# A change to a kernel

A Trainium2 kernel in raw Bass for eight cores. Each change is traced through the code before it is run; then its result is given, and at the end why.

## The inputs

From the reference program:

~~~python
D_MODEL = 1024
BATCH = 2
SEQ = 16384
DEPTH = 2
DEC_BATCH = 8
DEC_SEQ = 16
PAST_LEN = 1024
CHUNK = 64
WINDOW = 128
N_WIN_CHUNKS = WINDOW // CHUNK
HEAD_DIM = 64
N_Q_HEADS = 8
N_KV_HEADS = 2
GROUP = N_Q_HEADS // N_KV_HEADS
ATTN_WIDTH = N_Q_HEADS * HEAD_DIM
KV_WIDTH = N_KV_HEADS * HEAD_DIM
POOL_WINDOWS = (2, 4, 8, 16)
N_POOL_GROUPS = 4
POOL_WIDTH = 512
POOL_GROUP_DIM = POOL_WIDTH // N_POOL_GROUPS
POOL_MAXW = max(POOL_WINDOWS)
POOL_HIST = POOL_MAXW - 1
N_BRANCHES = 2
IN_WIDTH = ATTN_WIDTH + 2 * KV_WIDTH + POOL_WIDTH + N_BRANCHES * D_MODEL
D_FF = 2816
CONV_WIDTH = 3
CONV_HIST = CONV_WIDTH - 1
EPS = 1e-6
NEG_INF = -1e30
kernel_name = "hybrid_streaming_swa_pool_convffn_step"
def setup_inputs(seed: int = 0) -> dict:
    key = jax.random.key(seed)
    ks = jax.random.split(key, 24)
    def nrm(k, shape, scale):
        return jax.random.normal(k, shape, jnp.float32) * scale
    return {
        'x_prompt': nrm(ks[0], (BATCH, SEQ, D_MODEL), 1.0),
        'x_sample': nrm(ks[1], (DEC_BATCH, DEC_SEQ, D_MODEL), 1.0),
        'cache_k': nrm(ks[2], (DEPTH, DEC_BATCH, WINDOW, N_KV_HEADS, HEAD_DIM), 1.0),
        'cache_v': nrm(ks[3], (DEPTH, DEC_BATCH, WINDOW, N_KV_HEADS, HEAD_DIM), 1.0),
        'state_pool': nrm(ks[4], (DEPTH, DEC_BATCH, POOL_HIST, POOL_WIDTH), 1.0),
        'state_conv': nrm(ks[5], (DEPTH, DEC_BATCH, CONV_HIST, 2 * D_FF), 1.0),
        'norm_mix': 1.0 + nrm(ks[6], (DEPTH, D_MODEL), 0.05),
        'w_in': nrm(ks[7], (DEPTH, D_MODEL, IN_WIDTH), D_MODEL ** -0.5),
        'q_norm': 1.0 + nrm(ks[8], (DEPTH, HEAD_DIM), 0.05),
        'k_norm': 1.0 + nrm(ks[9], (DEPTH, HEAD_DIM), 0.05),
        'sinks': nrm(ks[10], (DEPTH, N_Q_HEADS), 1.0),
        'w_pool': nrm(ks[11], (DEPTH, N_POOL_GROUPS, POOL_GROUP_DIM, POOL_GROUP_DIM), POOL_GROUP_DIM ** -0.5),
        'pool_scale': 1.0 + nrm(ks[12], (DEPTH, POOL_WIDTH), 0.05),
        'w_br_attn': nrm(ks[13], (DEPTH, ATTN_WIDTH, D_MODEL), ATTN_WIDTH ** -0.5),
        'w_br_pool': nrm(ks[14], (DEPTH, POOL_WIDTH, D_MODEL), POOL_WIDTH ** -0.5),
        'gate_bias': nrm(ks[15], (DEPTH, N_BRANCHES, D_MODEL), 0.01),
        'w_out': nrm(ks[16], (DEPTH, D_MODEL, D_MODEL), D_MODEL ** -0.5),
        'norm_ffn': 1.0 + nrm(ks[17], (DEPTH, D_MODEL), 0.05),
        'w_up': nrm(ks[18], (DEPTH, D_MODEL, 2 * D_FF), D_MODEL ** -0.5),
        'conv_w': nrm(ks[19], (DEPTH, CONV_WIDTH, 2 * D_FF), CONV_WIDTH ** -0.5),
        'conv_b': nrm(ks[20], (DEPTH, 2 * D_FF), 0.01),
        'w_down': nrm(ks[21], (DEPTH, D_FF, D_MODEL), D_FF ** -0.5),
    }
~~~

## The kernel

This version passes the check below. Parts that the changes do not touch are left out, as marked.

~~~python
from contextlib import ExitStack
import numpy as np
import concourse.bass as bass
import concourse.mybir as mybir
from concourse.bass_utils import run_bass_kernel_spmd
F32 = mybir.dt.float32
BF16 = mybir.dt.bfloat16
ACTF = mybir.ActivationFunctionType
ALU = mybir.AluOpType
NCORES = 8
D = 1024
KT = 8
OWN = 4096
HALO = 384
TS = 16
TP = HALO + OWN
TT = TP + TS
EPS = 1e-6
DFF = 2816
NCH = 44
NJ = 22
PVL = 222
NXS = 4
NFG = 9
FW = 480
N0 = HALO + TS
NE = 194 + TS
MIX_UNITS = [("kv", 2048), ("q", 4096), ("pin", 4096), ("eg0", 4096), ("eg1", 4096), ("eg2", 4096), ("eg3", 4096),
             ("bra", 4096), ("brp", 4096), ("out0", 4096), ("out1", 4096)]
FFN_UNITS = [(f"up{f}", 4096) for f in range(11)] + [(f"dn{u}", 4096 if u < 5 else 2048) for u in range(6)]
UNITS = MIX_UNITS + FFN_UNITS
SIZE = dict(UNITS)
NU = len(UNITS)
UIDX = {n: i for i, (n, _) in enumerate(UNITS)}
OFF_G = [0, 8]
OFF_GB = 16
OFF_PS = 32
OFF_CW = [36, 80, 124]
OFF_CB = 168
OFF_GQ = 212
OFF_GK = 213
OFF_SK = 214
class Banks:
    def __init__(self, n=8):
        self.n = n
        self.clock = 0
        self.rel = {b: b - n for b in range(n)}
        self.busy = set()
        self.old = {}
    def get(self):
        b = min((b for b in range(self.n) if b not in self.busy), key=lambda x: self.rel[x])
        self.busy.add(b)
        return b
    def pair(self):
        c = [b for b in range(0, self.n, 2) if b not in self.busy and b + 1 not in self.busy]
        if not c:
            c = [b for b in range(self.n - 1) if b not in self.busy and b + 1 not in self.busy]
        b = min(c, key=lambda x: max(self.rel[x], self.rel[x + 1]))
        self.busy |= {b, b + 1}
        return b
    def put(self, *bs):
        for b in bs:
            self.clock += 1
            self.busy.discard(b)
            self.rel[b] = self.clock
# ... lines 66 to 122 left out
class Slots:
    def __init__(self):
        self.n = 0
        self.ends = {}
    def take(self, ended_by, slot=None):
        if slot is None:
            slot = self.n % NXS
            self.n += 1
        prev = self.ends.get(slot)
        self.ends[slot] = (f"xs{slot}", ended_by) if ended_by[0] == "st" else ("dve_xn", ended_by)
        return slot, prev
def order_of_work(mg, fg, nm):
    sl = Slots()
    out = []
    add = out.append
    ncast = [0]
    def cast():
        if ncast[0] < len(CASTS):
            add(("cast", ncast[0]))
            ncast[0] += 1
    def load(J, p, slot=None):
        J.slot[p], prev = sl.take((J.k, 2 * p + 1), slot)
        add(("load", J, p, prev))
    def rload(g, p, slot=None):
        g.slot[p], prev = sl.take(("st", g.k, p), slot)
        add(("rload", g, p, prev))
    def loads(J):
        for p in range(4):
            load(J, p)
    def scales(J):
        add(("root", J))
        for p in range(4):
            add(("scale", J, p))
    def projections(G, pooled=True):
        vs = [("v", G, t) for t in list(range(len(G.tiles))) + (["s"] if G.samp else [])]
        def p(j):
            return [("pin", G, j), ("win", G, j)] if pooled else []
        def d(j):
            return [("dT", G, j)] if pooled else []
        def q(c):
            return [("qk", G, c), ("sq", G, c)]
        return [q("k") + ([] if pooled else vs), p(3) + q(0) + [("rms", G, "k")], p(2) + q(1) + [("rms", G, 0)], p(1) + q(2) + [("rms", G, 1)] + d(3),
                q(3) + [("rms", G, 2)] + p(0), (vs[:2] if pooled else []) + [("rms", G, 3)] + (vs[2:] if pooled else []), d(2) + d(1) + d(0)
                + ([("pins", G)] if G.samp else []) + [("state", G)]]
    def att(G):
        n = len(G.att)
        steps = [[] for _ in range(2 * n + 1)]
        for a in range(n):
            steps[2 * a].append(("S", G, a))
            steps[2 * a + 1].append(("PV", G, a))
            steps[2 * a + 2].insert(0, ("T", G, a))
        return steps
    def att_close(*Gs):
        A = [(G, a) for G in Gs for a in range(len(G.att))]
        steps = []
        for i in range(len(A) + 2):
            steps.append(([("T",) + A[i - 2]] if 0 <= i - 2 < len(A) else []) + ([("PV",) + A[i - 1]] if 0 <= i - 1 < len(A) else [])
                         + ([("S",) + A[i]] if i < len(A) else []))
        return steps
    def att_wide(*Gs):
        A = [(G, a) for G in Gs for a in range(len(G.att))]
        steps = [[] for _ in range(2 * len(A) + 2)]
        for i, t in enumerate(A):
            steps[2 * i].append(("S",) + t)
            steps[2 * i + 2].insert(0, ("PV",) + t)
            steps[2 * i + 3].append(("T",) + t)
        return steps
    def mixer(l, i, steps):
        G, last = mg[l][i], i == 8
        job = nm[l, "f", 0] if last else nm[l, "m", i + 2] if l <= i <= 6 else None
        steps = list(steps)
        if last:
            for n in ("up0", "up1", "up2"):
                add(("wload", l, n))
        if job is not None:
            loads(job)
        for m in range(KT):
            add(("E", G, m))
            if steps:
                out.extend(steps.pop(0))
            if m in (1, 3, 5) and 1 <= i <= 7:
                cast()
            if job is not None:
                if 1 <= m <= 4:
                    add(("stat", job, m - 1))
                if m == 5:
                    add(("fold2", job))
                if m == 6:
                    add(("fold3", job))
            if last and m in (1, 3, 5):
                add(("wload", l, f"up{(m + 5) // 2}"))
                add(("wload", l, f"up{(m + 11) // 2}"))
        if last:
            add(("wload", l, "up9"))
            add(("wload", l, "up10"))
        if job is not None:
            scales(job)
        for p in range(4):
            rload(G, p)
        add(("F", G, 0, 0))
        while steps:
            out.extend(steps.pop(0))
        add(("F", G, 0, 1))
        for c in range(4):
            add(("Fx", G, c))
        add(("F", G, 1, 0))
        for c in range(4, 8):
            add(("Fx", G, c))
    def ffn_up(l, g, mid):
        for j in range(NJ):
            add(("up", g, j, 0))
            add(("up", g, j, 1))
            if j > 0:
                add(("gelu", g, j - 1))
            mid(j)
        add(("gelu", g, NJ - 1))
        if g.last or g.samp:
            add(("cstate", g))
    def ffn_down(l, g, job):
        add(("dn", g, 0, 0, 16))
        if job is not None:
            scales(job)
        for c in range(1, 4):
            add(("dn", g, c, 0, 16))
        for c in range(4):
            add(("dn", g, c, 16, NJ))
        for p in range(4):
            rload(g, p)
        for c in range(4):
            add(("dnx", g, c))
        for c in range(4, 8):
            add(("dn", g, c, 0, NJ))
        for c in range(4, 8):
            add(("dnx", g, c))
    def head():
        G0, G1, G2 = mg[0][0:3]
        n0, n1, n2 = (nm[0, "m", i] for i in range(3))
        for p in range(4):
            add(("x2k", n0, p))
        scales(n0)
        add(("xe", G0))
        for p in range(4):
            add(("x2k", n1, p))
        out.extend([("qk", G0, "k"), ("root", n1), ("sq", G0, "k"), ("scale", n1, 0)])
        out.extend([("v", G0, t) for t in (0, 1, 2, "s")])
        out.extend([("scale", n1, 1), ("scale", n1, 2), ("rms", G0, "k")])
        for c in range(4):
            out.extend([("qk", G0, c), ("sq", G0, c)] + ([("rms", G0, c - 1)] if c else []))
        out.extend([("scale", n1, 3), ("qk", G1, "k"), ("sq", G1, "k"), ("rms", G0, 3), ("v", G1, 0), ("v", G1, 1), ("rms", G1, "k"),
                    ("v", G1, 2), ("v", G1, 3), ("wpt", 0)])
        steps = att_wide(G0)
        def piece(*stages):
            out.extend(stages)
            if steps:
                out.extend(steps.pop(0))
        piece(("qk", G1, 0), ("sq", G1, 0))
        piece(("pin", G0, 3), ("win", G0, 3), ("pin", G0, 2), ("win", G0, 2))
        add(("rms", G1, 0))
        piece(("qk", G1, 1), ("sq", G1, 1))
        add(("dT", G0, 3))
        piece(("pin", G0, 1), ("win", G0, 1), ("pin", G0, 0), ("win", G0, 0))
        out.extend([("rms", G1, 1), ("dT", G0, 2)])
        piece(("qk", G1, 2), ("sq", G1, 2))
        add(("dT", G0, 1))
        piece(("pin", G1, 3), ("win", G1, 3))
        out.extend([("rms", G1, 2), ("dT", G0, 0)])
        piece(("qk", G1, 3), ("sq", G1, 3))
        piece(("pin", G1, 2), ("win", G1, 2))
        out.extend([("rms", G1, 3), ("pins", G0), ("state", G0), ("dT", G1, 3)])
        steps = att_wide(G1)
        piece(("pin", G1, 1), ("win", G1, 1))
        add(("pin", G1, 0))
        for f in range(4):
            add(("fold", 0, f))
        add(("win", G1, 0))
        steps = steps[1:]
        for j in (2, 1, 0):
            steps[6 - 2 * j] = steps[6 - 2 * j] + [("dT", G1, j)]
        return steps
    def change():
        g = fg[0][8]
        G0, G1, G2 = mg[1][0:3]
        n0, n1, n2 = (nm[1, "m", i] for i in range(3))
        def mid(j):
            if j == 0:
                loads(n1)
            if 1 <= j <= 4:
                add(("stat", n1, j - 1))
            if j == 6:
                add(("fold2", n1))
            if j == 7:
                add(("fold3", n1))
            if j == 8:
                scales(n1)
            if j == 10:
                loads(n0)
            if j in (11, 13, 15, 17):
                add(("stat", n0, (j - 11) // 2))
            if j == 18:
                add(("fold2", n0))
            if j == 19:
                add(("fold3", n0))
            if j in (3, 5, 7):
                add(("wload", 1, {3: "kv", 5: "q", 7: "pin"}[j]))
            if j == 13:
                add(("exp", 1))
        ffn_up(0, g, mid)
        add(("tables", 1))
        scales(n0)
        load(n2, 0, 4)
        load(n2, 1, 5)
        for p in projections(G1, False):
            out.extend(p)
        for c in range(4):
            add(("dn", g, c, 0, NJ))
        rload(g, 0, 0)
        rload(g, 1, 1)
        load(n2, 2, 2)
        load(n2, 3, 3)
        for c in range(4):
            add(("dnx", g, c))
        add(("xe", G0))
        for p in projections(G0):
            out.extend(p)
        for p in range(4):
            if p < 3:
                add(("pin", G1, 3 - p))
            add(("stat", n2, p))
        add(("wpt", 1))
        steps = att_close(G0, G1)
        for c in range(4, 8):
            add(("dn", g, c, 0, 11))
            out.extend(steps.pop(0))
            if c == 4:
                add(("fold2", n2))
            if c == 5:
                rload(g, 2, 0)
                rload(g, 3, 1)
            if c == 6:
                add(("fold3", n2))
                out.extend([("win", G1, 3), ("win", G1, 2), ("win", G1, 1)])
            add(("dn", g, c, 11, NJ))
        for c in range(4, 8):
            add(("dnx", g, c))
        scales(n2)
        for n in ("eg0", "brp", "bra", "eg1", "out0", "eg2", "eg3", "out1"):
            add(("wload", 1, n))
        add(("dT", G1, 3))
        *parts, rest = projections(G2)
        for p in parts:
            if p[0][0:2] == ("pin", G2):
                if p[0][2] == 3:
                    out.extend([("dT", G1, 2), ("pin", G1, 0), ("win", G1, 0)])
                if p[0][2] == 2:
                    add(("dT", G1, 1))
                if p[0][2] == 1:
                    add(("dT", G1, 0))
            out.extend(p)
            if steps:
                out.extend(steps.pop(0))
        while steps:
            out.extend(steps.pop(0))
        for f in range(4):
            add(("fold", 1, f))
        out.extend(rest)
    for l in range(2):
        begun = head() if l == 0 else []
        for i in range(9):
            steps = begun if i == 0 else att(mg[l][i + 1]) if i < 8 else []
            mixer(l, i, steps)
            if l <= i <= 6:
                for p in projections(mg[l][i + 2]):
                    out.extend(p)
        add(("corr", l))
        for g in fg[l]:
            if l == 0 and g.last:
                change()
                continue
            job = None if g.last else nm[l, "f", g.i + 1]
            def mid(j):
                if g.i == 0 and j % 2 == 0 and j >= 10:
                    add(("wload", l, f"dn{j // 2 - 5}"))
                if l == 0 and g.i > 0 and j in (2, 6, 10):
                    cast()
                if job is not None:
                    if j == 9:
                        loads(job)
                    if j in (11, 13, 15, 17):
                        add(("stat", job, (j - 11) // 2))
                    if j == 18:
                        add(("fold2", job))
                    if j == 20:
                        add(("fold3", job))
            ffn_up(l, g, mid)
            ffn_down(l, g, job)
    return out
CASTS = [(0, n) for n, _ in FFN_UNITS] + [(1, n) for n, _ in UNITS]
BASE = 16512
END = 229344
def build(marks, final):
    nc = bass.Bass("TRN2", target_bir_lowering=False)
    def din(name, shape, dt=F32):
        return nc.dram_tensor(name, list(shape), dt, kind="ExternalInput").ap()
    def dout(name, shape, dt=F32):
        return nc.dram_tensor(name, list(shape), dt, kind="ExternalOutput").ap()
    xT = din("xT", [KT, 128, TT])
    x0p = din("x0p", [4, 128, 2, N0])
    wun = din("wun", [2 * NU, 128, 4096])
    wpt_d = din("wpt", [2, 128, 512])
    pvec = din("pvec", [128, 2 * PVL])
    expA_d = din("expA", [128, 8, 128])
    expB_d = din("expB", [128, 8, 128])
    invc_d = din("invc", [128, 4, 16])
    ident_d = din("ident", [128, 128])
    hv_d = din("hv", [128, 1])
    ckT_d = din("ckT", [2, 128, 128])
    cktm_d = din("cktm", [2, 128, 128])
    cv_d = din("cv", [2, 128, 2, 64])
    sph_d = din("sph", [2, 128, 4, 16])
    scT_d = din("scT", [2, 128, NCH, 2])
    yT_o = dout("yT", [KT, 128, OWN + TS])
    kTo_o = dout("kTo", [2, 128, 128])
    vo_o = dout("vo", [2, 128, 128])
    po_o = dout("po", [2, 128, 4, 16])
    co_o = dout("co", [2, 128, NCH, 2])
    kTs_o = dout("kTs", [2, 128, TS])
    kcp_o = dout("kcp", [2, 128 - TS, 128])
    vs_o = dout("vs", [2, 128, 128])
    ps_o = dout("pso", [2, 128, 4, 16])
    cs_o = dout("cso", [2, 128, NCH, 2])
    xm = [nc.dram_tensor(f"xm{l}", [KT, 128, TT], F32, kind="Internal").ap() for l in range(2)]
    x1 = nc.dram_tensor("x1", [KT, 128, TT], F32, kind="Internal").ap()
    wb = nc.dram_tensor("wb", [2 * NU, 128, 4096], BF16, kind="Internal").ap()
    with ExitStack() as es:
        off = {}
        def tile(name, shape, dt, at_):
            n = (int(np.prod(shape[1:])) * (4 if dt == F32 else 2) + 31) // 32 * 32
            off[name] = (at_, at_ + n)
            assert at_ + n <= END, name
            return nc.alloc_sbuf_tensor_at(name, list(shape), dt, offset=at_)
        top = [BASE]
        def sb(name, shape, dt):
            t = tile(name, shape, dt, top[0])
            top[0] = off[name][1]
            return t
        pv = sb("pv", [128, 2 * PVL], F32)
        hgb = sb("hgb", [128, 32], F32)
        esink = sb("esink", [128, 16], F32)
        epst = sb("epst", [128, 1], F32)
# ... lines 472 to 488 left out
        def mixw(n):
            wt[n] = sb("w_" + n, [128, SIZE[n]], BF16)
        mixw("kv")
        mixw("q")
        mixw("pin")
        xn1 = sb("xn1", [128, KT, 512], BF16)
        dT1 = sb("dT1", [128, 4, 512], BF16)
        aT1 = sb("aT1", [128, 4, 512], BF16)
        expAB = [sb(f"exp{i}", [128, 8, 128], F32) for i in range(2)]
        PT = [sb(f"PT{i}", [128, 2, 1024], BF16) for i in range(2)]
        pinb = [sb(f"pinb{i}", [128, 528], F32) for i in range(3)]
        win = [sb(f"win{i}", [128, 528], F32) for i in range(2)]
        atok = [sb(f"atok{i}", [128, 512], BF16) for i in range(2)]
        kT = [sb(f"kT{i}", [128, 512], BF16) for i in range(2)]
# ... lines 503 to 535 left out
        M = off["mixT"][0]
# ... lines 537 to 556 left out
        psb = es.enter_context(nc.psum_tensor("psb", [128, 8, 512], F32))
        def pvc(l, o, n=1):
            return pv[:, l * PVL + o: l * PVL + o + n]
        def wv(n, k):
            return wt[n][:, 0:SIZE[n]].rearrange("p (k c) -> p k c", k=k)
        mg = [mixer_groups(l) for l in range(2)]
        fg = [ffn_groups(l) for l in range(2)]
        xn, aT, dT = [xn0, xn1], [aT0, aT1], [dT0, dT1]
        for l in range(2):
            for g in mg[l]:
# ... lines 567 to 570 left out
                g.off = g.qo = 0
                g.eA, g.eD, g.eM, g.q = aT[b], dT[b], mixT, qT
                if g.i == 0:
                    g.off = g.qo = g.C0
# ... lines 575 to 580 left out
                g.att = []
                for t, c in enumerate(g.tiles):
                    q0 = max(g.C0 - c, 0)
                    if q0 >= 128 or (g.i == 0 and t == 0):
# ... lines 585 to 596 left out
        for l in range(2):
            for g in mg[l]:
                J = nm[l, "m", g.i] = Norm()
# ... lines 600 to 602 left out
            for g in fg[l]:
                J = nm[l, "f", g.i] = Norm()
# ... lines 605 to 612 left out
        AG = order_of_work(mg, fg, nm)
        dram = {"xT": xT, "x1": x1, "xm0": xm[0], "xm1": xm[1]}
        def stored_by(src, t, n):
            if src == "xT":
                return []
            gs, segs = (mg[int(src[2])], "rsegs") if src[1] == "m" else (fg[0], "osegs")
            return [g for g in gs for (a, b, u) in (g.rsegs if segs == "rsegs" else g.osegs) if u < t + n and t < u + b - a]
        def rows(x, p, t, n):
            return x[2 * p:2 * p + 2, :, t:t + n].rearrange("k p t -> p k t")
        sems, value, bank = {}, {}, {}
        def sem(name):
            if name not in sems:
                sems[name] = es.enter_context(nc.semaphore(name))
            return sems[name]
        def up(name, key, n=1):
            value[name] = value.get(name, 0) + n
            marks[name, key] = value[name]
            return sem(name), n
        def at(name, key):
            assert not final or (name, key) in marks, (name, key)
            return sem(name), marks.get((name, key), 0)
        sq_turn = {it[1:]: i for i, it in enumerate([it for it in AG if it[0] == "sq"])}
        sq_at = list(sq_turn)
        pin_turn = {it[1:]: i for i, it in enumerate([it for it in AG if it[0] == "pin"])}
        pin_at = list(pin_turn)
        pb_at = [x for x in pin_at if x[0] is not mg[0][0]]
        pb_turn = {x: i for i, x in enumerate(pb_at)}
        def pin_tile(G, j):
            return pq0[:, j, :] if G is mg[0][0] else pinb[pb_turn[G, j] % 3]
        att_turn = {it[1:]: i for i, it in enumerate([it for it in AG if it[0] == "S"])}
        mix_turn = {it[1:]: i for i, it in enumerate([it for it in AG if it[0] == "E"])}
        mix_at = list(mix_turn)
        G0_, GL = mg[0][0], mg[0][8]
        def span_of(G, c):
            return 0 if c == "k" else G.C0
        def flat(G):
            return G.i < 2 + G.l
        PB = Banks()
        def pe(e):
            def take(key, *ended):
                b = PB.get()
                bank[key] = b
                old = PB.old.get(b)
                PB.old[b] = ended
                return b, old
            def sum_squares(J, kk):
                e.wait_ge(*at("dve_x2" if J.keep == 0 and kk % 2 else "act_x2", (J.k, kk)))
                e.matmul(out=psb[:, bank["n", J.k], J.A:J.B], lhsT=onesf[:, :], rhs=sqx[kk % 3][:, J.A:J.B],
                         start=kk == 0, stop=kk == 7).then_inc(*up("pe_x2", (J.k, kk)))
            e.wait_ge(*at("dve_const", 0))
            for it in AG:
# ... lines 664 to 682 left out
                elif k == "qk":
# ... lines 684 to 696 left out
                    X, O = (G.X, 0) if c == "k" else (G.eX, G.off)
# ... lines 698 to 705 left out
                    if c == "k" and G is G0_:
                        sum_squares(mg[0][1].J, KT - 1)
                elif k == "rms":
                    c = it[2]
                    a, s = span_of(G, c), sq_turn[G, c] % 2
                    b, old = take(("rms", G.k, c), "act_ln", (G.k, c))
                    if old:
                        e.wait_ge(*at(*old))
# ... lines 714 to 718 left out
                elif k == "v":
# ... lines 720 to 729 left out
                    PB.put(b)
                elif k == "pin":
                    j = it[2]
                    a = 0 if G.own else G.C0 - 16
                    w = wv("pin", 8)
                    name = "dve_dT" if not flat(G) else "act_pinS" if G.samp else "act_pin"
                    b, old = take(("pin", G.k, j), name, (G.k, j))
                    if old:
                        e.wait_ge(*at(*old))
# ... lines 739 to 747 left out
                    if flat(G):
                        PB.put(b)
                elif k == "dT":
                    if not flat(G):
                        PB.put(bank["pin", G.k, it[2]])
                elif k == "S":
                    a = it[2]
# ... lines 755 to 757 left out
                    if nkc == TS:
                        e.wait_ge(*at("kcache", G.l))
                    for X, (kx, nk) in enumerate(((kp, 128), (kc, nkc))):
                        b = PB.pair()
                        bank["s", G.k, a, X] = b
# ... lines 763 to 922 left out
        def act(e):
# ... lines 924 to 930 left out
            for it in AG:
# ... lines 932 to 977 left out
                elif k == "sq":
# ... lines 979 to 988 left out
                    e.activation(out=sq[n % 2][:, a:G.N], in_=psb[:, bank["qk", G.k, c], a:G.N],
                                 func=ACTF.Square).then_inc(*up("act_sq", (G.k, c)))
                elif k == "rms":
                    c = it[2]
                    a, n = span_of(G, c), sq_turn[G, c]
# ... lines 994 to 996 left out
                    r = srt[n % 2][:, a:G.N]
                    e.activation(out=r, in_=psb[:, bank["rms", G.k, c], a:G.N], func=ACTF.Ln, bias=epst[:, 0:1],
                                 scale=1.0).then_inc(*up("act_ln", (G.k, c)))
                    e.wait_ge(*at("act_ln", (G.k, c)))
                    e.activation(out=r, in_=r, func=ACTF.Exp, scale=-0.5).then_inc(*up("act_rt", (G.k, c)))
                elif k == "pin":
                    j = it[2]
                    pb, b = pin_tile(G, j), bank["pin", G.k, j]
                    if pb_turn.get((G, j), 0) >= 3:
                        P, pj = pb_at[pb_turn[G, j] - 3]
                        e.wait_ge(*at("dve_dT", (P.k, pj)))
                        e.wait_ge(*at("pool_ph", (P.k, pj)))
                    e.wait_ge(*at("pe_pin", (G.k, j)))
                    if G.own:
# ... lines 1011 to 1072 left out
                elif k == "wload":
                    l, n = it[1:]
                    i = l * NU + UIDX[n]
                    if n == "up0":
                        e.wait_ge(*at("pe_out", (mg[l][7].k, 7)))
                        e.wait_ge(*at("dve_res", (mg[l][7].k, 7)))
                        e.wait_ge(*at("pool_ph", (mg[l][8].k, 0)))
                        for st in ("st_kp", "st_ph", "st_kn", "st_pss"):
                            e.wait_ge(*at(st, l))
# ... lines 1082 to 1084 left out
                    elif n == "dn0":
                        e.wait_ge(*at("pe_out", (mg[l][8].k, 7)))
                    elif n in ("kv", "q", "pin"):
                        e.wait_ge(*at("pe_up", ("0f8", {"kv": 1, "q": 3, "pin": 5}[n], 1)))
                    elif n == "eg0":
                        e.wait_ge(*at("dve_xn", (mg[1][2].k, 3)))
# ... lines 1091 to 1104 left out
        def add_squares(e, J, p):
            for h in range(2):
                kk = 2 * p + h
                if kk == 0:
                    continue
                e.wait_ge(*at("act_x2", (J.k, kk)))
                if kk > 1:
                    e.wait_ge(*at(f"{J.adds}_x2s", (J.k, kk - 1)))
                e.tensor_tensor(out=sqx[0][:, J.A:J.B], in0=sqx[0][:, J.A:J.B], in1=sqx[1 + kk % 2][:, J.A:J.B],
                                op=ALU.add).then_inc(*up(f"{J.adds}_x2s", (J.k, kk)))
        def halves_of_sum(e, J):
            A, B = J.A, J.B
            e.wait_ge(*at("act_fold", (J.k, 1)))
            e.tensor_tensor(out=sqx[0][:, A:B], in0=sqx[0][:, A:B], in1=sqx[1][:, A:B],
                            op=ALU.add).then_inc(*up(f"{J.adds}_hl", (J.k, "sum")))
            if J in norm_before:
                e.wait_ge(*at("pe_norm", norm_before[J].k))
            e.wait_ge(*at(f"{J.adds}_hl", (J.k, "sum")))
            e.tensor_copy(out=nhl[:, 1, A:B], in_=sqx[0][:, A:B]).then_inc(*up(f"{J.adds}_hl", (J.k, "high")))
            e.wait_ge(*at(f"{J.adds}_hl", (J.k, "high")))
            e.tensor_tensor(out=nhl[:, 0, A:B], in0=sqx[0][:, A:B], in1=nhl[:, 1, A:B],
                            op=ALU.subtract).then_inc(*up(f"{J.adds}_hl", (J.k, "sub")))
        def dve(e):
# ... lines 1128 to 1135 left out
            for it in AG:
# ... lines 1137 to 1169 left out
                elif k == "rms":
                    c = it[2]
                    r, b = srt[sq_turn[G, c] % 2], bank["qk", G.k, c]
                    if c == "k" and G.i >= 3:
                        P = mg[G.l][G.i - 1]
# ... lines 1175 to 1188 left out
                elif k == "v":
# ... lines 1190 to 1192 left out
                    if t == 0 and G.i >= 3:
                        P = mg[G.l][G.i - 1]
# ... lines 1195 to 1202 left out
                    e.tensor_copy(out=dst, in_=src.rearrange("p (g d) -> p g d", g=2)).then_inc(*up("dve_v", (G.k, t)))
                elif k == "dT":
                    j = it[2]
                    n = G.N if G.own else G.PE - G.C0
                    pb, cur = pin_tile(G, j), win[win_last[G, j]]
                    src = pb[:, 16:16 + n] if flat(G) else psb[:, bank["pin", G.k, j], 0:n]
                    o = G.eD[:, j, G.C0 - G.off:G.PE - G.off]
                    e.wait_ge(*at("pool_win", (G.k, j, j)))
# ... lines 1211 to 1222 left out
                    ins.then_inc(*up("dve_dT", (G.k, j)))
                elif k == "pins":
                    e.wait_ge(*at("c_sph", G.l))
                    e.tensor_copy(out=pS0[:, :, 0:16], in_=sph[G.l][:, :, :]).then_inc(*up("dve_ph", G.k))
# ... lines 1227 to 1269 left out
                elif k == "PV":
                    a = it[2]
                    n, pi, b = G.att[a][1], att_turn[G, a] % 2, bank["pv", G.k, a]
                    O = psb[0:n, b:b + 2, 0:260].rearrange("p g (h e) -> p g h e", h=4)
# ... lines 1274 to 1355 left out
                        else:
                            ins = e.tensor_tensor(out=x, in0=psb[:, b, a:z], in1=x, op=ALU.add)
                    ins.then_inc(*up("dve_dn", (G.k, m)))
        win_first, win_last = {}, {}
        z = 0
        for (G, j) in pin_at:
            win_first[G, j] = 1 - z
            z = win_last[G, j] = (1 - z + j) % 2
        def first_load(e, n, parts=1):
            h = SIZE[n] // parts
            for i in range(parts):
                e.dma_start(out=wt[n][:, i * h:(i + 1) * h], in_=wun[UIDX[n], :, i * h:(i + 1) * h]).then_inc(*up(f"w0_{n}_{'ab'[i]}" if parts > 1 else "w0_" + n, 0, 16))
        def pool(e):
            first_load(e, "kv")
            for b in range(2):
                e.memset(Vw[b][:, :, :, 64:66], 1.0)
            e.memset(Vcache[:, :, 64:66], 1.0)
            e.memset(Vsam[:, :, 64:66], 1.0)
            e.wait_ge(*at("c_hv", 0))
            e.tensor_copy(out=Vg0[:, :, :, 64:66].rearrange("p t g e -> p (t g) e"),
                          in_=hvt[:, 0:1].unsqueeze(1).to_broadcast([128, 6, 2])).then_inc(*up("pool_ones", 0))
            e.wait_ge(*at("xst1_0", 0))
            first_load(e, "q", 2)
            first_load(e, "pin", 2)
            e.dma_start(out=ident[:], in_=ident_d).then_inc(*up("c_ident", 0, 16))
            e.dma_start(out=kcache[:], in_=ckT_d[0]).then_inc(*up("kcache", 0, 16))
            e.dma_start(out=Vcache[:, :, 0:64], in_=cv_d[0]).then_inc(*up("Vcache", 0, 16))
            for n in ("brp", "eg0", "bra", "eg1", "eg2", "eg3"):
                first_load(e, n)
            e.wait_ge(*at("dve_xn", (mg[0][1].k, 7)))
            first_load(e, "out0")
            for it in AG:
                k, G = it[0], it[1]
                if k == "load" and G.zero is not None:
                    J, p, prev = it[1:]
                    if prev:
                        e.wait_ge(*at(*prev))
                    e.memset(xs[J.slot[p]][:, :, J.zero[0]:J.zero[1]], 0.0).then_inc(*up("pool_zero", (J.k, p)))
                elif k == "stat" and G.adds == "pool":
                    add_squares(e, G, it[2])
                elif k == "fold2" and G.adds == "pool":
                    halves_of_sum(e, G)
                elif k == "win":
                    j = it[2]
                    i = pin_turn[G, j]
                    pb, n = pin_tile(G, j), G.N if G.own else G.PE - G.C0
                    if G.own:
                        P = mg[G.l][G.i - 1]
                        if pb_turn[G, j] >= 3:
                            Q, qj = pb_at[pb_turn[G, j] - 3]
                            e.wait_ge(*at("dve_dT", (Q.k, qj)))
                        e.wait_ge(*at("pool_ph", (P.k, j)))
                        e.tensor_copy(out=pb[:, 0:16], in_=phist[:, j, :]).then_inc(*up("pool_h0", (G.k, j)))
                        e.wait_ge(*at("pool_h0", (G.k, j)))
                    e.wait_ge(*at("act_pin", (G.k, j)))
                    cur, z = pb, win_first[G, j]
                    for s in range(j + 1):
                        d, lo = 1 << s, 16 - sum(1 << u for u in range(s + 1, j + 1))
                        if s == 1 and i > 0:
                            Q, qj = pin_at[i - 1]
                            e.wait_ge(*at("dve_dT", (Q.k, qj)))
                        if s == 0 and i > 1:
                            Q, qj = pin_at[i - 2]
                            e.wait_ge(*at("dve_dT", (Q.k, qj)))
                        if s == 0 and i > 0:
                            Q, qj = pin_at[i - 1]
                            e.wait_ge(*at("pool_win", (Q.k, qj, qj)))
                        if s > 0:
                            e.wait_ge(*at("pool_win", (G.k, j, s - 1)))
                        e.tensor_tensor(out=win[z][:, lo:16 + n], in0=cur[:, lo:16 + n], in1=cur[:, lo - d:16 + n - d],
                                        op=ALU.add).then_inc(*up("pool_win", (G.k, j, s)))
                        cur, z = win[z], 1 - z
                    if G.l == 1 and G.i == 0 and j == 3:
                        e.wait_ge(*at("st_ph", 0))
                    e.tensor_copy(out=phist[:, j, :], in_=pb[:, n:n + 16]).then_inc(*up("pool_ph", (G.k, j)))
                elif k == "E" and G.l == 0 and G.i == 0 and it[2] == 0:
                    e.wait_ge(*at("dve_dT", (G.k, 0)))
                    first_load(e, "out1")
                elif k == "cast":
                    n = it[1]
                    l, u = CASTS[n]
                    i = l * NU + UIDX[u]
                    if n >= 4:
                        e.wait_ge(*at(f"cast{n % 4}", CASTS[n - 4]))
                    e.dma_start(out=wb[i, :, 0:SIZE[u]], in_=wun[i, :, 0:SIZE[u]]).then_inc(*up(f"cast{n % 4}", (l, u), 16))
                elif k == "corr":
                    l = it[1]
                    w0, w1, hs = pvc(l, OFF_CW[0], NCH), pvc(l, OFF_CW[1], NCH), hists[l]
                    e.wait_ge(*at("c_hist", l))
                    e.tensor_tensor(out=corr[:, :, 0], in0=hs[:, :, 0], in1=w0, op=ALU.mult)
                    e.tensor_tensor(out=corr[:, :, 1], in0=hs[:, :, 1], in1=w0, op=ALU.mult)
                    e.tensor_tensor(out=ctmp[:, :], in0=hs[:, :, 1], in1=w1, op=ALU.mult).then_inc(*up("pool_cm", l))
                    e.wait_ge(*at("pool_cm", l))
                    e.tensor_tensor(out=corr[:, :, 0], in0=corr[:, :, 0], in1=ctmp[:, :], op=ALU.add).then_inc(*up("pool_cs", l))
                    e.wait_ge(*at("pool_cs", l))
                elif k == "up" and G.samp:
                    j, h = it[2:]
                    u = (uv if h else ug)[((G.l * NFG + G.i) * NJ + j) % 3][:, G.n + 2:G.n + 4]
                    e.wait_ge(*at("dve_tap", (G.k, j, h)))
                    e.tensor_tensor(out=u, in0=u, in1=corr[:, h * NJ + j, :], op=ALU.add).then_inc(*up("pool_corr", (G.k, j, h)))
                elif k == "gelu" and it[2] < NJ - 2:
                    j = it[2]
                    n = ((G.l * NFG + G.i) * NJ + j) % 3
                    if j == 0 and G.i > 0:
                        e.wait_ge(*at("pe_dn", (fg[G.l][G.i - 1].k, 7)))
                    if G.samp:
                        e.wait_ge(*at("pool_corr", (G.k, j, 1)))
                    e.wait_ge(*at("dve_tap", (G.k, j, 1)))
                    e.wait_ge(*at("act_gelu", (G.k, j)))
                    e.tensor_tensor(out=actT[:, j, 0:G.NN], in0=ug[n][:, 0:G.NN], in1=uv[n][:, 0:G.NN],
                                    op=ALU.mult).then_inc(*up("pool_mul", (G.k, j)))
                elif k == "tables":
                    e.wait_ge(*at("pe_up", ("0f8", NJ - 1, 1)))
                    e.dma_start(out=kcache[:], in_=ckT_d[1]).then_inc(*up("kcache", 1, 16))
                    e.dma_start(out=Vcache[:, :, 0:64], in_=cv_d[1]).then_inc(*up("Vcache", 1, 16))
                    for b in range(2):
                        e.memset(Vw[b][:, :, :, 64:66], 1.0)
                    e.memset(Vcache[:, :, 64:66], 1.0)
                    e.memset(Vsam[:, :, 64:66], 1.0)
                    e.memset(Vg0[:, 2, :, 64:66], 1.0)
                    e.tensor_copy(out=Vg0[:, 0:2, :, 64:66].rearrange("p t g e -> p (t g) e"),
                                  in_=hvt[:, 0:1].unsqueeze(1).to_broadcast([128, 4, 2])).then_inc(*up("pool_ones", 1))
        def sp(e):
            e.dma_start(out=pv[:, 0:PVL], in_=pvec[:, 0:PVL]).then_inc(*up("c_pv", 0, 16))
            e.dma_start(out=xst[0][:, 0:2, :], in_=x0p[0]).then_inc(*up("xst0_0", 0, 16))
            e.dma_start(out=xst[0][:, 4:6, :], in_=x0p[2]).then_inc(*up("xst0_2", 0, 16))
            e.dma_start(out=hvt[:], in_=hv_d).then_inc(*up("c_hv", 0, 16))
            e.dma_start(out=xst[1][:, 0:2, :], in_=rows(xT, 0, HALO, 512)).then_inc(*up("xst1_0", 0, 16))
            e.dma_start(out=xst[1][:, 4:6, :], in_=rows(xT, 2, HALO, 512)).then_inc(*up("xst1_2", 0, 16))
            e.wait_ge(*at("c_pv", 0))
            e.dma_start(out=pv[:, PVL:], in_=pvec[:, PVL:]).then_inc(*up("c_pv", 1, 16))
            e.dma_start(out=invc[:], in_=invc_d).then_inc(*up("c_invc", 0, 16))
            e.dma_start(out=wraw[:], in_=wpt_d[0]).then_inc(*up("c_wpt", 0, 16))
            e.dma_start(out=sph[0][:], in_=sph_d[0]).then_inc(*up("c_sph", 0, 16))
            e.wait_ge(*at("c_sph", 0))
            e.dma_start(out=sph[1][:], in_=sph_d[1]).then_inc(*up("c_sph", 1, 16))
            e.wait_ge(*at("w0_q_a", 0))
            for i, d in enumerate((expA_d, expB_d)):
                e.dma_start(out=expAB[i][:], in_=d).then_inc(*up(f"exp{i}", 0, 16))
            for it in AG:
                k, G = it[0], it[1]
                if k == "load":
                    J, p, prev = it[1:]
                    s = J.slot[p]
                    if J.k == "0m2" and p == 0:
                        e.wait_ge(*at("w0_eg0", 0))
                    if prev:
                        e.wait_ge(*at(*prev))
                    if s >= NXS and p == 0:
                        e.wait_ge(*at("pe_up", ("0f8", NJ - 1, 1)))
                        e.wait_ge(*at("pool_mul", ("0f8", NJ - 3)))
                        e.wait_ge(*at("dve_mul", ("0f8", NJ - 1)))
                    for (a, b, t) in J.segs:
                        for g in stored_by(J.src, t, b - a):
                            e.wait_ge(*at(f"xs{g.slot[p]}", ("st", g.k, p)))
                        e.dma_start(out=xs[s][:, :, a:b], in_=rows(dram[J.src], p, t, b - a)).then_inc(*up(f"xs{s}", ("ld", J.k, p), 16))
                elif k == "rload":
                    g, p, prev = it[1:]
                    s = g.slot[p]
                    if prev:
                        e.wait_ge(*at(*prev))
                    src, segs = ("xT" if g.l == 0 else "x1", g.rsegs) if isinstance(g, Group) else (f"xm{g.l}", g.osegs)
                    for (a, b, t) in segs:
                        for h in stored_by(src, t, b - a):
                            e.wait_ge(*at(f"xs{h.slot[p]}", ("st", h.k, p)))
                        e.dma_start(out=xs[s][:, :, a:b], in_=rows(dram[src], p, t, b - a)).then_inc(*up(f"xs{s}", ("rl", g.k, p), 16))
                elif k == "Fx" and it[2] % 2:
                    p = it[2] // 2
                    s = G.slot[p]
                    e.wait_ge(*at("dve_res", (G.k, it[2])))
                    for (a, b, t) in G.rsegs:
                        e.dma_start(out=rows(xm[G.l], p, t, b - a), in_=xs[s][:, :, a:b]).then_inc(*up(f"xs{s}", ("st", G.k, p), 16))
                elif k == "dnx":
                    m = it[2]
                    p, h = m // 2, m % 2
                    s = G.slot[p]
                    if G.l == 1 and G.last:
                        if h == 0:
                            e.wait_ge(*at("dve_dn", (G.k, m)))
                            e.dma_start(out=yT_o[m, :, G.t0 - HALO:G.t0 - HALO + G.n], in_=xs[s][:, 0, 0:G.n]).then_inc(
                                *up(f"xs{s}", ("st", G.k, p), 16))
                    elif h == 1:
                        e.wait_ge(*at("dve_dn", (G.k, m)))
                        for (a, b, t) in G.osegs:
                            o = rows(x1, p, t, b - a) if G.l == 0 else rows(yT_o, p, t - HALO, b - a)
                            e.dma_start(out=o, in_=xs[s][:, :, a:b]).then_inc(*up(f"xs{s}", ("st", G.k, p), 16))
                elif k == "state":
                    if G.samp:
                        e.wait_ge(*at("dve_qk", (G.k, "k")))
                        e.dma_start(out=kTs_o[G.l], in_=kn32s[:, :]).then_inc(*up("st_kn", G.l, 16))
                        e.wait_ge(*at("dve_pss", G.k))
                        e.dma_start(out=ps_o[G.l], in_=pss[:, :, :]).then_inc(*up("st_pss", G.l, 16))
                    if G.last:
                        e.wait_ge(*at("dve_qk", (G.k, "k")))
                        e.dma_start(out=kTo_o[G.l], in_=kn32p[:, :]).then_inc(*up("st_kp", G.l, 16))
                        e.wait_ge(*at("pool_ph", (G.k, 0)))
                        e.dma_start(out=po_o[G.l], in_=phist[:, :, :]).then_inc(*up("st_ph", G.l, 16))
                elif k == "v" and (it[2] == "s" or (G.last and it[2] == 3)):
                    t = it[2]
                    e.wait_ge(*at("dve_v", (G.k, t)))
                    o = vs_o[G.l, 128 - TS:128, :] if t == "s" else vo_o[G.l]
                    e.dma_start(out=o, in_=o32[0:TS if t == "s" else 128, :]).then_inc(*up("st_o32", (G.k, t), 16))
                elif k == "cstate":
                    if G.last:
                        e.wait_ge(*at("act_st", (G.k, NJ - 1, 1)))
                        e.dma_start(out=co_o[G.l], in_=hpo[:, :, :]).then_inc(*up("st_hp", G.l, 16))
                    else:
                        e.wait_ge(*at("act_st", (G.k, NJ - 1, 1)))
                        e.dma_start(out=cs_o[G.l], in_=hso[:, :, :]).then_inc(*up("st_hs", G.l, 16))
                elif k == "F" and G.l == 0 and G.i == 0 and it[2:] == (0, 0):
                    for l in range(2):
                        if l:
                            e.wait_ge(*at("c_hist", 0))
                        e.dma_start(out=hists[l][:], in_=scT_d[l]).then_inc(*up("c_hist", l, 16))
                        e.dma_start(out=vs_o[l, 0:128 - TS, :], in_=cv_d[l, TS:128].rearrange("s g d -> s (g d)")).then_inc(*up("st_dd", 0, 16))
                        e.dma_start(out=kcp_o[l], in_=cktm_d[l, TS:128, :]).then_inc(*up("st_dd", 0, 16))
                elif k == "exp":
                    e.wait_ge(*at("pe_up", ("0f8", 11, 1)))
                    for i, d in enumerate((expA_d, expB_d)):
                        e.dma_start(out=expAB[i][:], in_=d).then_inc(*up(f"exp{i}", 1, 16))
                elif k == "tables":
                    e.wait_ge(*at("pe_up", ("0f8", NJ - 1, 1)))
                    e.dma_start(out=wraw[:], in_=wpt_d[1]).then_inc(*up("c_wpt", 1, 16))
# ... lines 1579 to 1587 left out
def build_nc():
    marks = {}
    build(marks, False)
    return build(marks, True)
def _fm(a, k):
    C = a.shape[1]
    return np.ascontiguousarray(a.reshape(k, 128, C).transpose(1, 0, 2)).reshape(128, k * C)
def _pack_units(w_in, w_br_attn, w_br_pool, w_out, w_up, w_down):
    out = np.zeros((2 * NU, 128, 4096), np.float32)
    def put(l, n, a):
        out[l * NU + UIDX[n], :, 0:a.shape[1]] = a
    for l in range(2):
# ... lines 1600 to 1602 left out
        put(l, "q", _fm(q, 8))
        put(l, "pin", _fm(wi[:, 768:1280], 8))
        for mp in range(4):
            g0 = wi[:, 1280 + mp * 256: 1280 + (mp + 1) * 256]
# ... lines 1607 to 1636 left out
def _const_tables():
# ... lines 1638 to 1648 left out
    t = np.arange(16)
    for g, w in enumerate((2, 4, 8, 16)):
        inv_any[:, g, :] = 1.0 / w
        inv_first[:, g, :] = 1.0 / np.minimum(t + 1, w)
    return expA, expB, ident, inv_any, inv_first
_NC_CACHE = {}
def kernel(x_prompt, x_sample, cache_k, cache_v, state_pool, state_conv,
# ... lines 1656 to 1663 left out
    B = x_prompt.shape[0]
# ... lines 1665 to 1689 left out
    R = res.results
# ... lines 1691 to 1698 left out
    def kfix(a):
        return np.ascontiguousarray(a.transpose(0, 2, 1)).reshape(2, a.shape[2], 2, 64)
    def pfix(a):
        return np.ascontiguousarray(a[:, :, :, 1:16].transpose(0, 3, 2, 1)).reshape(2, 15, 512)
    def cfix(a):
        return np.ascontiguousarray(a.transpose(0, 3, 2, 1)).reshape(2, 2, NCH * 128)
# ... lines 1705 to 1717 left out
~~~

## The check

Each version is built for the chip and then run in the instruction-level simulator with its race detector on. The run must end, and the outputs must be finite and agree with the reference within bounds. A version can fail by a data race, a semaphore race, a deadlock, NaN or inf, wrong values, a read of memory that it has not written, or a refusal by the build. The simulator fills memory that was never written with NaN and refuses most reads of bytes that still belong to an earlier tile.

## Change 1, to the kernel above

~~~diff
--- before.py
+++ after.py
@@ -284,20 +284,17 @@
         out.extend([("rms", G1, 1), ("dT", G0, 2)])
         piece(("qk", G1, 2), ("sq", G1, 2))
         add(("dT", G0, 1))
-        piece(("pin", G1, 3), ("win", G1, 3))
+        piece(("pin", G1, 3))
         out.extend([("rms", G1, 2), ("dT", G0, 0)])
         piece(("qk", G1, 3), ("sq", G1, 3))
-        piece(("pin", G1, 2), ("win", G1, 2))
-        out.extend([("rms", G1, 3), ("pins", G0), ("state", G0), ("dT", G1, 3)])
+        piece(("pin", G1, 2))
+        out.extend([("rms", G1, 3), ("pins", G0), ("state", G0)])
         steps = att_wide(G1)
-        piece(("pin", G1, 1), ("win", G1, 1))
-        add(("pin", G1, 0))
+        piece(("pin", G1, 1))
         for f in range(4):
             add(("fold", 0, f))
-        add(("win", G1, 0))
         steps = steps[1:]
-        for j in (2, 1, 0):
-            steps[6 - 2 * j] = steps[6 - 2 * j] + [("dT", G1, j)]
+        steps[6] = steps[6] + [("win", G1, 3), ("win", G1, 2), ("win", G1, 1)]
         return steps
     def change():
         g = fg[0][8]
@@ -391,7 +388,10 @@
             steps = begun if i == 0 else att(mg[l][i + 1]) if i < 8 else []
             mixer(l, i, steps)
             if l <= i <= 6:
-                for p in projections(mg[l][i + 2]):
+                for n, p in enumerate(projections(mg[l][i + 2])):
+                    if i == 0:
+                        out.extend({1: [("dT", mg[0][1], 3), ("pin", mg[0][1], 0), ("win", mg[0][1], 0), ("dT", mg[0][1], 2)],
+                                    2: [("dT", mg[0][1], 1)], 3: [("dT", mg[0][1], 0)]}.get(n, []))
                     out.extend(p)
         add(("corr", l))
         for g in fg[l]:
@@ -1430,6 +1430,7 @@
                     e.tensor_copy(out=phist[:, j, :], in_=pb[:, n:n + 16]).then_inc(*up("pool_ph", (G.k, j)))
                 elif k == "E" and G.l == 0 and G.i == 0 and it[2] == 0:
                     e.wait_ge(*at("dve_dT", (G.k, 0)))
+                    e.wait_ge(*at("pool_ph", (G.k, 0)))
                     first_load(e, "out1")
                 elif k == "cast":
                     n = it[1]
@@ -1498,7 +1499,7 @@
                     J, p, prev = it[1:]
                     s = J.slot[p]
                     if J.k == "0m2" and p == 0:
-                        e.wait_ge(*at("w0_eg0", 0))
+                        e.wait_ge(*at("w0_brp", 0))
                     if prev:
                         e.wait_ge(*at(*prev))
                     if s >= NXS and p == 0:
~~~

### Trace

1. The hunks in order.
- `head()`: ("win", G1, 3/2/1) leave the head and are appended to `steps[6]`. ("pin", G1, 0), ("win", G1, 0) and all four ("dT", G1, j) leave too. Touched: `pinb`, `win`, `phist`, `dT1`, `xn1`, semaphores `dve_dT`, `pool_win`, `pool_ph`, `act_pin`.
- Main loop: for i == 0 the parts of `projections(mg[0][2])` get preludes at n = 1, 2, 3 holding those items of G1.
- `pool`, item E of G0, m = 0: an extra wait on `pool_ph` (G0, 0) before `first_load(e, "out1")`.
- `sp`, load of 0m2, p = 0: the wait moves from `w0_eg0` to `w0_brp`.

2. Place of the moved items. If G1 has four attention tiles, `att_wide(G1)` has 10 steps. One `piece` pops index 0, then `steps[1:]` drops old index 1, which is empty because T entries begin at index 3. Eight remain. `steps[6]` is old index 8, ("PV", G1, 3), popped after E m = 6. The old code also used index 6 (j = 0), so it exists. The new AG order is: pins G1 3, 2, 1 in the head; wins 3, 2, 1 at m = 6; then at part 1 dT 3, pin 0, win 0, dT 2, pin G2 3, win G2 3; at part 2 dT 1, then pin G2 2; at part 3 dT 0, then pin G2 1. Each item occurs exactly once.

3. `pin_turn` numbers: G0 3, 2, 1, 0 are 0 to 3; G1 3, 2, 1, 0 are 4 to 7; G2 3 is 8. `pb_turn`: G1 3, 2, 1 are 0, 1, 2 (pinb0, 1, 2), G1 0 is 3 (pinb0), G2 3 is 4 (pinb1), G2 2 is 5 (pinb2), G2 1 is 6 (pinb0). The wins run in the same order as the pins, so `win_first` and `win_last`, computed over `pin_at`, still describe the alternation.

4. Is a `pinb` slot overwritten too early? ACT pin (G1, 0) waits `dve_dT` (G1, 3) and `pool_ph` (G1, 3), both put before it in AG. Pin (G2, 3) waits for dT and ph of (G1, 2); that dT closes the part 1 prelude. Pin (G2, 2) needs (G1, 1), whose dT is the part 2 prelude. Pin (G2, 1) needs (G1, 0), whose dT is the part 3 prelude. Every reader, DVE or Pool, has a wait, and none points forward in AG. The Pool copy of history into `pb[:, 0:16]` for turn 3 waits `dve_dT` of turn 0, and the pool's own earlier reads of pinb0 are covered by the `pool_win` chain and by ACT's `pool_ph` wait through `act_pin`; the history copy itself precedes that `act_pin` wait, but `pool_ph` (P, 0) with P = G0 is only count 4. Question: is the earlier `phist` copy out of pinb0 (turn 0, reading columns n to n+15) in conflict with the new write to columns 0 to 15? With n = 512 those are columns 512 to 527, disjoint. The win reads of columns 0 to 15 by (G1, 3) feed `pool_win` (G1, 3, 3), on which `dve_dT` (G1, 3) waited. Ordered.

5. The forward waits on Pool are where a cycle could arise. `win` has `if s == 1 and i > 0` on `dve_dT` of `pin_at[i - 1]`.
- win (G1, 3), i = 4: needs dT (G0, 1) and dT (G0, 0), both in the head. It runs through.
- win (G1, 2), i = 5: s = 0 needs dT (G0, 0); s = 1 needs dT (G1, 3), which DVE reaches only in part 1 of the projections. Pool stands still from m = 6 until then.
- win (G1, 1), i = 6: s = 0 needs dT (G1, 3); s = 1 needs dT (G1, 2), which needs only `pool_win` (G1, 2, 2).
- win (G1, 0), i = 7: only s = 0, needing dT (G1, 2) and `act_pin` (G1, 0), and ACT needs dT (G1, 3).
- win (G2, 3), i = 8: s = 0 needs dT (G1, 1), s = 1 needs dT (G1, 0) in part 3, which needs `pool_win` (G1, 0, 0), already done.

6. Does DVE need Pool work queued behind the standing win before it reaches dT (G1, 3)? In mixer 0 the stats come at m = 1 to 4 and fold2 at m = 5, all ahead of the wins at m = 6, so any `add_squares` or `halves_of_sum` on Pool has been issued. Casts are excluded by `1 <= i`. fold3 and scale have no Pool branch; `rload` is on SP. Between m = 6 and part 1 Pool has only the wins. The same holds between parts 1 and 3, where Pool holds win (G2, 3) and win (G2, 2); DVE has the rms items and dT 1, dT 0, whose wins stand earlier. No cycle.

7. PSUM. `flat(G1)` is 1 < 2, so pin (G1, 0) takes a bank and puts it back at once, with ("act_pin", key) as its end. A later taker waits that mark; ACT's item precedes it in AG. G2 is not flat, so its pin banks stay busy until dT (G2, j), whose relative place is unchanged. The dT items of G1 do nothing on PE. The extra take at part 1 is transient.

8. `xn1` is now read by pin (G1, 0) after mixer 0. Is it overwritten by then? `xn = [xn0, xn1]`, and mixer 0 scales 0m2; lines 567 to 570, with the choice of b, are left out. E (G1, m) in mixer 1 reads G1's normalised input after this point anyway, so the buffer has to live longer than the moved pin. The new `dT1` writes precede E (G1) in AG, and `dve_dT` order 3, 2, 1, 0 is kept, so a wait on the last one covers all.

9. `phist`: win (G1, j) reads it after `pool_ph` (G0, j) and `pool_h0`, then overwrites it; win (G2, j) waits `pool_ph` (G1, j). The order is preserved. The pool's explicit semaphores also satisfy the Trainium skill's GPSIMD warning that consecutive Pool instructions are no barrier between the Q7 cores.

10. `first_load(e, "out1")`. Formerly the pool queue held win (G1, 0) before it, and with it the waits on `pool_ph` (G0, 0) and on dT (G1, 2), so the load came later. Now it needs `dve_dT` (G0, 0) and `pool_ph` (G0, 0). The awaited tile suggests `pq0` beneath `w_out1`; the allocation lines are left out. Readers of `pq0`: DVE dT of G0 (four, order 3 to 0, the last awaited), Pool win sums (under dT), and the `phist` copies, the fourth of which the new wait names. `pool_ph` is cumulative, so value 4 covers the other three. The win (G0, 0) item precedes E in AG, so Pool does not wait on its own future. A further tenant of that region cannot be seen; no printed line shows one.

11. SP: `w0_brp` is issued by Pool in the same run of loads as `w0_eg0`, after identical waits. Neither implies that a compute reader has finished, so the wait guarded no buffer that `brp` leaves open; it is pacing. `w0_brp` is raised once by 16 on a semaphore of its own.

12. Correction to step 4's wording: for (G1, 0) the history copy relies on `dve_dT` (G1, 3) and on disjoint columns; this stands even without the later `act_pin` wait. ACT's write to columns from 16 up, which does reach the copied tail, waits `pool_ph` (G1, 3).

13. Weighing. No forward wait closes a cycle, and every reuse of `pinb`, `win` and `phist` has its semaphore. The riskiest new access is the earlier DMA into `w_out1`, closed by `e.wait_ge(*at("pool_ph", (G.k, 0)))` together with the `dve_dT` wait, as far as printed lines go. The remaining risk is an unseen tenant of that region. The forecast is that the version should pass.

Verdict before the run: it passes the check (chance of passing: 86 in 100).

### Result

The version passed the check.

## Why change 1 passed

A near version failed with a data race:

~~~text
RaceCondition: Single-core race (core 0)
WRITE(w_out1_123) without proper synchronization with prior op READ(pq0_136) which is Pool instruction #38, but this WRITE is only synchronized with Pool instructions through #37. The current op is SDMA packets on SWDGE queue 0 (qPoolDynamic) engines 0,1,2,3,4,5,6,7,8,9,10,11,12,13,14,15 (#15 on engine 0).
Prior Instruction I-35030 :  PL TensorCopy out=[dt.float32@phist_100_set:[[64, 128], [1, 16]]] in=[dt.float32@pq0_136_set+194:[[840, 128], [1, 16]]]  update:S[pool_ph]++1
[cut]
~~~

From that version to this one:

~~~diff
--- before.py
+++ after.py
@@ -1431,4 +1431,5 @@
                 elif k == "E" and G.l == 0 and G.i == 0 and it[2] == 0:
                     e.wait_ge(*at("dve_dT", (G.k, 0)))
+                    e.wait_ge(*at("pool_ph", (G.k, 0)))
                     first_load(e, "out1")
                 elif k == "cast":
~~~

The change takes ("win", G1, 0) out of the head. Before, that item stood on the Pool queue ahead of `first_load(e, "out1")` and brought `e.wait_ge(*at("pool_ph", (P.k, j)))` with P = G0, j = 0. After the move, only `dve_dT` (G0, 0) would remain from those two.

`dve_dT` (G0, 0) covers DVE's reads of `pq0` and the window sums it waited for. It does not cover Pool's own later copy, `e.tensor_copy(out=phist[:, j, :], in_=pb[:, n:n + 16])`, which reads `pq0` and raises `pool_ph`. The near version had no wait for it, and the message names that pair: WRITE(w_out1_123) against READ(pq0_136), "Pool instruction #38", synchronised only "through #37", prior instruction I-35030, a TensorCopy to `phist_100_set` with `update:S[pool_ph]++1`.

The rule shown by the message is that a DMA issued from Pool's queue is not ordered behind an earlier Pool read by queue position; a wait that covers that read, or an explicit drain, is needed. The Trainium skill on GPSIMD agrees that completion gates only what waits on the semaphore. The added `e.wait_ge(*at("pool_ph", (G.k, 0)))` is the only differing line, and this version passes. What the near version does on a chip is not run.

The trace in hindsight. Step 10 decided it: it saw that the moved item carried the `pool_ph` wait and that the new line covers the fourth `phist` copy.

Step 4 holds with step 12's correction: `pool_ph` (G0, 0) is count 4 and does not cover the copy out of pinb0 for (G1, 3), which raises count 5, but that copy reads `pb[:, n:n + 16]`, disjoint from columns 0 to 15.

False: step 9's wording that win (G1, j) reads `phist` after `pool_h0`. That read is the copy that raises `pool_h0`; of `pool_ph` (G0, j) and `pool_h0` only the first is awaited before it, and the wait on `pool_h0` follows it and stands before the overwrite. The order that step 9 concludes is still right.

Step 2's four attention tiles and step 8's lifetime of `xn1` rested on left-out lines; step 10 guessed that `pq0` lies under `w_out1`. The message confirms that overlap, and the pass settles, for the simulator only, the doubt about another tenant.

To carry over. When work is moved off a queue ahead of a DMA that reuses a buffer, list the waits that went with it, and check that each engine's last read of the old tile, including reads by the issuing Pool itself, is covered by a semaphore wait or an explicit drain.
